# A change to a kernel

A Trainium2 kernel in Tile for eight cores. Each change is traced through the code before it is run; then its result is given, and at the end why.

## The inputs

From the reference program:

~~~python
D_MODEL = 1024
BATCH = 1
SEQ = 512
DEPTH = 2
N_A = DEPTH // 2
N_B = DEPTH - N_A
DIFF_HEADS = 8
DIFF_HEAD_DIM = 64
DIFF_V_DIM = 2 * DIFF_HEAD_DIM
DIFF_QK_WIDTH = DIFF_HEADS * 2 * DIFF_HEAD_DIM
DIFF_V_WIDTH = DIFF_HEADS * DIFF_V_DIM
MLA_HEADS = 8
MLA_NOPE = 128
MLA_ROPE = 64
MLA_V = 128
Q_LORA = 384
KV_LORA = 256
D_FF = 4 * D_MODEL
ROPE_THETA = 10000.0
EPS = 1e-6
SUBLN_EPS = 1e-5
Q_BLOCK = 128
kernel_name = "yoco_diffattn_mla_hybrid"
_drawn_inputs = setup_float32
def setup_float32(seed: int = 0) -> dict:
    key = jax.random.key(0)
    ks = jax.random.split(key, 24)
    return {
        "x": jax.random.normal(ks[0], (BATCH, SEQ, D_MODEL), jnp.float32),
        "attn_norm_g": _g(ks[1], (DEPTH, D_MODEL)),
        "w_qkv_a": _w(ks[2], (N_A, D_MODEL, 2 * DIFF_QK_WIDTH + DIFF_V_WIDTH), D_MODEL),
        "lambda_q1": 0.1 * jax.random.normal(ks[3], (N_A, DIFF_HEAD_DIM), jnp.float32),
        "lambda_k1": 0.1 * jax.random.normal(ks[4], (N_A, DIFF_HEAD_DIM), jnp.float32),
        "lambda_q2": 0.1 * jax.random.normal(ks[5], (N_A, DIFF_HEAD_DIM), jnp.float32),
        "lambda_k2": 0.1 * jax.random.normal(ks[6], (N_A, DIFF_HEAD_DIM), jnp.float32),
        "subln_g": _g(ks[7], (N_A, DIFF_V_DIM)),
        "w_o_a": _w(ks[8], (N_A, DIFF_V_WIDTH, D_MODEL), DIFF_V_WIDTH),
        "kv_in_norm_g": _g(ks[9], (D_MODEL,)),
        "w_dkv": _w(ks[10], (D_MODEL, KV_LORA + MLA_ROPE), D_MODEL),
        "kv_norm_g": _g(ks[11], (KV_LORA,)),
        "w_ukv": _w(ks[12], (KV_LORA, MLA_HEADS * (MLA_NOPE + MLA_V)), KV_LORA),
        "w_dq": _w(ks[13], (N_B, D_MODEL, Q_LORA), D_MODEL),
        "q_norm_g": _g(ks[14], (N_B, Q_LORA)),
        "w_uq": _w(ks[15], (N_B, Q_LORA, MLA_HEADS * (MLA_NOPE + MLA_ROPE)), Q_LORA),
        "w_o_b": _w(ks[16], (N_B, MLA_HEADS * MLA_V, D_MODEL), MLA_HEADS * MLA_V),
        "mlp_norm_g": _g(ks[17], (DEPTH, D_MODEL)),
        "w_up": _w(ks[18], (DEPTH, D_MODEL, D_FF), D_MODEL),
        "w_down": _w(ks[19], (DEPTH, D_FF, D_MODEL), D_FF),
        "final_norm_g": _g(ks[20], (D_MODEL,)),
    }
def setup_float32(seed=0):
    import zlib
    import numpy as np
    out = dict(_drawn_inputs(seed))
    spreads = {}
    factors = {'lambda_q1': 2.863,
     'lambda_q2': 8.0,
     'subln_g': 3.788,
     'kv_in_norm_g': 8.0,
     'kv_norm_g': 8.0,
     'q_norm_g': 8.0,
     'mlp_norm_g': 2.678,
     'final_norm_g': 2.941}
    for name, (base, spread) in spreads.items():
        noise = np.random.default_rng([zlib.crc32(name.encode()), seed]).standard_normal(out[name].shape)
        drawn = base * np.exp(spread * noise) if base else spread * noise
        out[name] = __import__('jax').numpy.asarray(drawn.astype(out[name].dtype))
    for name, factor in factors.items():
        out[name] = (out[name] * factor).astype(out[name].dtype)
    return out
def setup_inputs():
    return {k: jnp.asarray(v).astype(jnp.bfloat16) for k, v in setup_float32(0).items()}
~~~

## The kernel

This version passes the check below. Parts that the changes do not touch are left out, as marked.

~~~python
import math
import numpy as np
import ml_dtypes
import concourse.bass as bass
from concourse.masks import make_identity
from concourse import mybir
F16 = mybir.dt.float16
F32 = mybir.dt.float32
BF = mybir.dt.bfloat16
AF = mybir.ActivationFunctionType
OP = mybir.AluOpType
AX = mybir.AxisListType
CORES = ("core_a", "core_b", "hbm")
GROUPS = [list(range(8))]
def input_shard_spec():
    return {
        "x": (None, CORES, None),
        "w_up": (None, None, CORES),
        "w_down": (None, CORES, None),
        "w_ukv": (None, CORES),
        "w_uq": (None, None, CORES),
    }
def _tables():
# ... lines 24 to 27 left out
    cs = np.concatenate([c1, c1, s1, s1], axis=0)
# ... lines 29 to 35 left out
    dup = np.tile(np.eye(64, dtype=np.float32), (2, 2))
    f16 = np.concatenate([eye, perm, 16.0 * eye, dup, cs], axis=1).astype(np.float16)
    rep4 = np.tile(np.eye(32, dtype=np.float32), (1, 4))
    sm = np.concatenate([c1, s1, rep4], axis=1).astype(np.float16)
    mask = np.where(np.arange(128)[None, :] > np.arange(128)[:, None], -1e30, 0.0).astype(np.float32)
    one = np.ones((128, 128), np.float32)
    bf = np.concatenate([mask, one / 128.0], axis=1).astype(ml_dtypes.bfloat16)
    return f16, bf, sm
def kernel(tc, ins, outs):
    nc = tc.nc
    V, A, T, G, SY = nc.vector, nc.scalar, nc.tensor, nc.gpsimd, nc.sync
# ... lines 47 to 50 left out
    ET = mybir.EngineType
    EPS = 1e-6
    lam_init = 0.8 - 0.6 * math.exp(0.0)
    with tc.sbuf_pool(name="w", bufs=1) as W, tc.sbuf_pool(name="s", bufs=2) as S, \
# ... lines 55 to 57 left out
        def bank(name, dt=F32, shape=(128, 512)):
            return PB.tile(list(shape), dt, name=name, tag="bk")
        def small(name, shape=(128, 512), dt=F32):
            return PM.tile(list(shape), dt, name=name, tag="sm")
        def after(dma, comp):
            tc.add_manual_dep(dma.ins if hasattr(dma, "ins") else dma, comp.ins.name if hasattr(comp, "ins") else comp.name,
                              mybir.DependencyInfo(mybir.DependencyClass.Sync, mybir.DependencyReason.DATA),
                              reason="keep bulk loads away from the exchanges")
        xo = W.tile([64, 1024], BF, name="xo")
        pid = SY.partition_id()
        A.dma_start(xo[:], ins["x"][0])
        gA = W.tile([16, 128], BF, name="gA")
        A.dma_start(gA[:], ins["attn_norm_g"][:, :].rearrange("l (k p) -> (l k) p", p=128))
        smt = W.tile([32, 1152], F16, name="smt")
        A.dma_start(smt[:], sm_d[:, :])
        eyeb_t = W.tile([128, 128], BF, name="eyeb_t")
        make_identity(nc, eyeb_t[:])
        wq = W.tile([128, 8, 3, 128], BF, name="wq")
        def load_wq(j):
            return SY.dma_start(wq[:, :, j, :],
                                ins["w_qkv_a"][0, :, bass.ds(pid * 128 + 1024 * j, 128)]
                                .rearrange("(k p) c -> p k c", p=128))
        tf = W.tile([128, 1024], F16, name="tf")
        tbf = W.tile([128, 256], BF, name="tbf")
        load_wq(0)
        load_wq(1)
        gB = W.tile([38, 128], BF, name="gB")
        rows = {}
        r0 = 0
        lq = W.tile([128, 4, 64], BF, name="lq")
        wo = [W.tile([128, 8, 1024], BF, name="wo0", tag="wo"), None]
        wup = [W.tile([128, 8, 512], BF, name=f"wup{l}") for l in range(2)]
        wdn = [W.tile([128, 4, 1024], BF, name=f"wdn{l}") for l in range(2)]
        wdkv = W.tile([128, 8, 384], BF, name="wdkv")
        wdq = W.tile([128, 8, 384], BF, name="wdq")
        wukv = W.tile([128, 2, 256], BF, name="wukv")
        wuq = W.tile([128, 3, 256], BF, name="wuq")
        cso = W.tile([128, 64], F16, name="cso")
        def load_wo(l, key, h):
            v = ins[key].rearrange("l (h p) d -> p (l h) d", p=128)
            return SY.dma_start(wo[l][:, 4 * h:4 * h + 4, :], v[:, 4 * h:4 * h + 4, :])
        def load_up(l, h):
            v = ins["w_up"][l].rearrange("(k p) c -> p k c", p=128)
            return SY.dma_start(wup[l][:, 4 * h:4 * h + 4, :], v[:, 4 * h:4 * h + 4, :])
        def load_dn(l, h):
            v = ins["w_down"][l].rearrange("(k p) c -> p k c", p=128)
            return SY.dma_start(wdn[l][:, 2 * h:2 * h + 2, :], v[:, 2 * h:2 * h + 2, :])
        def load_rest(mm):
            nonlocal r0
            after(load_wq(2), mm)
            SY.dma_start(tf[:, 0:256], f16_d[:, 0:256])
            SY.dma_start(tbf[:], bf_d[:, :])
            load_wo(0, "w_o_a", 0)
            for i, nme in enumerate(["lambda_q1", "lambda_k1", "lambda_q2", "lambda_k2"]):
                SY.dma_start(lq[:, i, :], ins[nme][0:1, :].to_broadcast([128, 64]))
            for key, ap, n in (("mlp", ins["mlp_norm_g"][:, :].rearrange("l (k p) -> (l k) p", p=128), 16),
                               ("kvin", ins["kv_in_norm_g"][:].rearrange("(k p) -> k p", p=128), 8),
                               ("fin", ins["final_norm_g"][:].rearrange("(k p) -> k p", p=128), 8),
                               ("kvn", ins["kv_norm_g"][:].rearrange("(k p) -> k p", p=128), 2),
                               ("qn", ins["q_norm_g"][:, :].rearrange("l (k p) -> (l k) p", p=128), 3),
                               ("sub", ins["subln_g"][:, :], 1)):
                SY.dma_start(gB[r0:r0 + n, :], ap)
                rows[key] = (r0, n)
                r0 += n
            load_wo(0, "w_o_a", 1)
            SY.dma_start(tf[:, 256:1024], f16_d[:, 256:1024])
            SY.dma_start(cso[:], f16_d[:, bass.ds(pid * 64 + 512, 64)])
            for h in range(2):
                load_up(0, h)
            for h in range(2):
                load_dn(0, h)
        eye16f, perm = tf[:, 0:128], tf[:, 128:256]
        eyex16, dup, cs = tf[:, 256:384], tf[:, 384:512], tf[:, 512:1024]
        maskb, one128b = tbf[:, 0:128], tbf[:, 128:256]
        eyeb = eyeb_t[:]
        zer = W.tile([128, 512], BF, name="zer")
        V.memset(zer[:], 0.0)
        A.preload_act_table_set("natural_log_exp_and_others")
        epst = W.tile([128, 3], F32, name="epst")
# ... lines 137 to 139 left out
        oneb_t = W.tile([128, 128], BF, name="oneb_t")
        V.memset(oneb_t[:], 1.0)
        oneb = oneb_t[:]
        one16 = W.tile([1, 1], F16, name="one16")
        V.memset(one16[:], 1.0)
        def warm(n, cols=512):
            dm = bank("dm")
            for _ in range(n):
                T.matmul(dm[:, 0:cols], zer[:, 0:128], zer[:, 0:cols], start=True, stop=True)
        def rsqrt(out, in_, e, bias=0.0):
            n = in_.shape[-1]
            ln = S.tile([128, 256], F32, name="ln")
            A.activation(ln[:, 0:n], in_, AF.Ln, bias=epst[:, e:e + 1])
            A.activation(out, ln[:, 0:n], AF.Exp, scale=-0.5, bias=bias)
# ... lines 154 to 156 left out
        gTA = W.tile([128, 16], F32, name="gTA")
        V.tensor_copy(gTA[:], g_ps[:])
        PIECES = [(0, 2), (4, 6), (2, 4), (6, 8)]
        XP = [(0, 2), (2, 5), (5, 8)]
        xR = [W.tile([128, hi - lo, 512], F16, name=f"xR{lo}") for lo, hi in XP]
        rx = W.tile([128, 8, 64], F16, name="rx")
        YP = [(0, 2), (2, 4), (4, 6), (6, 7), (7, 8)]
        oR = [W.tile([128, 8, 64], F16, name=f"oR{l}") for l in range(2)]
        hR = [[W.tile([128, 8, (hi - lo) * 64], F16, name=f"hR{l}{lo}") for lo, hi in PIECES] for l in range(2)]
        rR = [W.tile([128, 8, 64], F32, name=f"rR{l}") for l in range(2)]
        yR = [[W.tile([128, 8, (hi - lo) * 64], F16, name=f"yR{l}{lo}") for lo, hi in YP] for l in range(2)]
        cRk = W.tile([128, 3, 512], F16, name="cRk")
        cRq = W.tile([128, 3, 512], F16, name="cRq")
        fR = [W.tile([128, 8, 256], BF, name=f"fR{h}") for h in range(2)]
        shared = [t[:] for t in oR + rR + fR + [cRk, cRq, rx] + xR] + [t[:] for l in hR + yR for t in l]
        with tc.collective(replica_groups=GROUPS, shared_outs=shared, sems=32) as cc:
            sems = iter(cc.sems)
            def bcast(dst, src, **pat):
                s = next(sems)
                inc = cc.remote_dma_broadcast_einops(dst[:], src, remote_sem=s, **pat)
                cc.wait_inc(s, inc, acquire=[dst[:]])
            def stats(sq, st):
                for k in range(8):
                    T.matmul(st, oneb, sq[:, k * 64:(k + 1) * 64], start=(k == 0), stop=(k == 7))
            xop = [bank("xop", BF, (128, 4, 64)) for _ in range(2)]
            xgo = W.tile([128, 8, 64], F16, name="xgo", tag="hn")
            xoT = W.tile([128, 512], BF, name="xoT")
            sqx = W.tile([128, 512], BF, name="sqx", tag="sqm")
# ... lines 185 to 198 left out
            rxo = W.tile([128, 64], F16, name="rxo")
            rsqrt(rxo[:], stx[:, 0:64], 0)
            csp = [bank("csp") for _ in range(2)]
# ... lines 202 to 210 left out
            cosr = W.tile([128, 512], F16, name="cosr")
            sinr = W.tile([128, 512], F16, name="sinr")
            z = [bank(f"z{j}") for j in range(2)]
            rs0 = W.tile([128, 4], F32, name="rs0")
# ... lines 215 to 227 left out
            qr = W.tile([128, 512], F16, name="qr")
            kr = W.tile([128, 512], F16, name="kr")
            zt = {}
            for j in (1, 0):
                za = S.tile([128, 512], F16, name="za")
                zb = S.tile([128, 512], F16, name="zb")
                if j == 1:
                    zz = z[j][:]
                else:
                    zc = W.tile([128, 512], F16, name="zc", tag="sqm")
# ... lines 238 to 242 left out
            v_sb = W.tile([128, 4, 128], F16, name="v_sb")
            def rope_out(j, dst, sc):
                zo = bank("zo")
                T.matmul(zo[:], eye16f, zt[j][0][:], start=True, stop=False)
                T.matmul(zo[:], perm, zt[j][1][:], start=False, stop=True)
                A.activation(dst[:], zo[:], AF.Copy, scale=sc)
            def vblock(b):
                for k in range(8):
                    T.matmul(vp[:, b, :], xk[k][:, b * 128:(b + 1) * 128], wq[:, k, 2, :],
                             start=(k == 0), stop=(k == 7))
            warm(3)
            rope_out(1, kr, 1.0)
            vp = bank("vp", F32, (128, 4, 128))
            vblock(0)
            rope_out(0, qr, 0.125)
            for b in range(1, 4):
                vblock(b)
            for b in range(4):
                A.activation(v_sb[:, b, :], vp[:, b, :], AF.Copy, scale=rs0[:, b:b + 1])
            gB_ps = small("gB_ps", (128, 38), BF)
            gTB = W.tile([128, 38], F32, name="gTB")
            def gain(key, lo=0, n=None):
                s, cnt = rows[key]
                n = cnt if n is None else n
                return gTB[:, s + lo:s + lo + n]
            gsub = W.tile([128, 1], F32, name="gsub")
            lp = W.tile([128, 2, 64], F32, name="lp")
            ls = W.tile([128, 2], F32, name="ls")
            le = W.tile([128, 2], F32, name="le")
            nlam = W.tile([128, 1], F32, name="nlam")
            def gain_ops():
                V.tensor_copy(gTB[:], gB_ps[:])
                V.tensor_scalar(gsub[:], gain("sub"), 1.0 - lam_init, None, OP.mult)
            p_t = {i: (i + 1) * 128 for i in range(4)}
            class Attn:
                def __init__(self, ncomp, sp, ap, scores, v, ob, tag):
                    self.n, self.sp, self.ap, self.scores, self.v, self.ob = ncomp, sp, ap, scores, v, ob
                    self.l = W.tile([128, 4, 2], F32, name="l" + tag)
                    self.nm = W.tile([128, 4, 2], F32, name="nm" + tag)
                    self.r = W.tile([128, 4, 2], F32, name="r" + tag)
                    self.p = [W.tile([128, 2, p_t[i]], F16, name=f"p{i}{tag}", tag=f"p{i}") for i in range(4)]
                    self.dg = [W.tile([128, 2, 128], F16, name=f"dgs{i}{tag}", tag=f"dgs{i}") for i in range(4)]
                    self.at = [W.tile([128, p_t[i]], F16, name=f"at{i}{tag}", tag=f"at{i}") for i in range(4)]
                def S(self, i):
                    for c in range(self.n):
                        self.scores(c, self.sp[i][c], i, p_t[i])
                    for c in range(self.n):
                        T.matmul(self.sp[i][c][:, p_t[i] - 128:p_t[i]], eyeb, maskb, start=False, stop=True,
                                 skip_group_check=True)
                def mx(self, i):
                    for c in range(self.n):
                        V.tensor_reduce(self.nm[:, i, c:c + 1], self.sp[i][c], AX.X, OP.max, negate=True)
                def ex(self, i):
                    for c in range(self.n):
                        A.activation(self.p[i][:, c, :], self.sp[i][c], AF.Exp, bias=self.nm[:, i, c:c + 1],
                                     accum_out=self.l[:, i, c:c + 1])
                def rec(self, i):
                    n = self.n
                    V.reciprocal(self.r[:, i, 0:n], self.l[:, i, 0:n])
                    self.dgs(i)
                def dgs(self, i):
                    n = self.n
                    V.tensor_scalar(self.dg[i][:, 0, :], eye16f, self.r[:, i, 0:1], None, OP.mult)
                    if n == 2:
                        V.tensor_scalar(self.dg[i][:, 1, :], eye16f, self.r[:, i, 1:2], nlam[:], OP.mult, OP.mult)
                def tr(self, i):
                    self.ap[i] = bank("ap")[:, 0:p_t[i]]
                    for kb in range(i + 1):
                        for c in range(self.n):
                            T.matmul(self.ap[i][:, kb * 128:(kb + 1) * 128], self.p[i][:, c, kb * 128:(kb + 1) * 128],
                                     self.dg[i][:, c, :], start=(c == 0), stop=(c == self.n - 1))
                def ev(self, i, eng):
                    if eng is A:
                        A.activation(self.at[i][:], self.ap[i], AF.Copy)
                    else:
                        V.tensor_copy(self.at[i][:], self.ap[i])
                def pv(self, i):
                    ob = self.ob[i // 2][:, (i % 2) * 128:(i % 2 + 1) * 128]
                    for kb in range(i + 1):
                        T.matmul(ob, self.v[:, kb, :],
                                 self.at[i][:, kb * 128:(kb + 1) * 128], start=(kb == 0), stop=(kb == i))
            onT = W.tile([128, 512], F16, name="onT", tag="onT")
            def s_diff(c, sp, i, n):
                T.matmul(sp, qr[c * 64:(c + 1) * 64, i * 128:(i + 1) * 128], kr[c * 64:(c + 1) * 64, 0:n],
                         start=True, stop=False, skip_group_check=True)
# ... lines 328 to 330 left out
            sp[0] = [t[:, 256:384] for t in t10]
            a1 = Attn(2, sp, {}, s_diff, v_sb, None, "d")
            for i in (3, 2, 1, 0):
                a1.S(i)
            T.transpose(gB_ps[:], gB[:], eyeb[0:38, 0:38])
            warm(7)
# ... lines 337 to 341 left out
            a1.mx(0)
            V.tensor_tensor(lp[:], lq[:, 0:4:2, :], lq[:, 1:4:2, :], OP.mult)
            V.tensor_reduce(ls[:], lp[:], AX.X, OP.add)
            A.activation(le[:], ls[:], AF.Exp)
            a1.ex(1)
            a1.ex(0)
            V.tensor_tensor(nlam[:], le[:, 1:2], le[:, 0:1], OP.subtract)
            V.reciprocal(a1.r[:, 3, :], a1.l[:, 3, :])
            V.tensor_scalar(nlam[:], nlam[:], lam_init, None, OP.subtract)
            a1.dgs(3)
            a1.rec(2)
            a1.tr(3)
            a1.ev(3, A)
            a1.tr(2)
            a1.rec(1)
            a1.ev(2, V)
# ... lines 358 to 362 left out
            a1.tr(0)
            a1.pv(2)
            osq = W.tile([128, 512], BF, name="osq")
            orr = W.tile([128, 512], F32, name="orr")
            def subln_a(h):
                sl = slice(h * 256, (h + 1) * 256)
                A.activation(osq[:, sl], a1.ob[h][:, 0:256], AF.Square)
            def subln_b(h):
                sl = slice(h * 256, (h + 1) * 256)
                ost = bank("ost")
                T.matmul(ost[:, 0:256], one128b, osq[:, sl], start=True, stop=True)
                lnt = S.tile([128, 256], F32, name="ln")
                A.activation(lnt[:], ost[:, 0:256], AF.Ln, bias=epst[:, 1:2])
                return lambda: A.activation(orr[:, sl], lnt[:], AF.Exp, scale=-0.5)
            def subln_c(h):
                sl = slice(h * 256, (h + 1) * 256)
                V.scalar_tensor_tensor(onT[:, sl], a1.ob[h][:, 0:256], gsub[:], orr[:, sl], OP.mult, OP.mult)
# ... lines 380 to 388 left out
            gain_ops()
# ... lines 390 to 400 left out
            def layer(l, gate, mid, post):
                sq = W.tile([128, 512], BF, name=f"sqm{l}", tag="sqm")
                hn = W.tile([128, 512], F16, name=f"hn{l}", tag="hn")
# ... lines 404 to 419 left out
                def up_mm(f, pi, gated):
                    lo, hi = PIECES[pi]
                    for k in range(lo, hi):
                        mm = T.matmul(ups[f][:].rearrange("p (r t) -> p r t", r=8),
                                      wup[l][:, k, f * 128:(f + 1) * 128],
                                      hR[l][pi][:, :, (k - lo) * 64:(k - lo + 1) * 64],
                                      start=(k == 0), stop=(pi == 3 and k == hi - 1))
                        if gated and k == lo:
                            gate(pi, mm)
# ... lines 429 to 432 left out
                rp = W.tile([128, 64], F32, name=f"rp{l}", tag="rp")
# ... lines 434 to 440 left out
                act = [W.tile([128, 512], F16, name=f"act{l}{f}", tag=f"act{f}") for f in range(4)]
                rv = rR[l][:].rearrange("p r t -> p (r t)")
                for f in range(4):
                    t = S.tile([128, 512], F16, name="relu")
                    V.scalar_tensor_tensor(t[:], ups[f][:], 0.0, rv, OP.max, OP.mult)
                    A.activation(act[f][:], t[:], AF.Square, scale=0.25)
                def y_out(q, lo, c0, n, src, eng):
                    dst = y_t[q][:, :, c0, :] if n == 8 else y_t[q][:, lo:lo + n, c0, :]
                    if eng is A:
                        A.activation(dst, src.rearrange("p (s t) -> p s t", s=n), AF.Copy)
                    else:
                        V.tensor_copy(dst, src.rearrange("p (s t) -> p s t", s=n))
                mid(0)
                y_t = []
                for q, (lo, hi) in enumerate(YP):
                    n = hi - lo
                    y_t.append(W.tile([128, 8, n, 64], F16, name=f"y{l}{q}", tag=f"y{q}"))
                    yp = [bank("yp") for _ in range(2)]
                    def dn(c, f, cs, out):
                        T.matmul(out, wdn[l][:, f, (lo + c) * 128:(lo + c + 1) * 128], act[f][:, cs],
                                 start=(f == 0), stop=(f == 3), skip_group_check=True)
# ... lines 462 to 487 left out
            def gate0(pi, mm):
                if pi == 0:
                    after(SY.dma_start(wdkv[:, :, 0:320], ins["w_dkv"].rearrange("(k p) c -> p k c", p=128)), mm)
                    return
                wo[1] = W.tile([128, 8, 1024], BF, name="wo1")
                d = [SY.dma_start(wdq[:], ins["w_dq"][0].rearrange("(k p) c -> p k c", p=128)),
                     SY.dma_start(wukv[:], ins["w_ukv"].rearrange("(k p) c -> p k c", p=128)),
                     SY.dma_start(wuq[:, :, 0:192], ins["w_uq"][0].rearrange("(k p) c -> p k c", p=128)),
                     load_wo(1, "w_o_b", 0)]
                after(d[0], mm)
            wukvg, wuqg = wukv[:].bitcast(F16), wuq[:].bitcast(F16)
            def rotate0(step):
                if step == 0:
                    G.tensor_scalar(wdkv[:, :, 320:352], wdkv[:, :, 288:320], -1.0, None, OP.mult)
                    G.tensor_copy(wdkv[:, :, 352:384], wdkv[:, :, 256:288])
                if step == 2:
                    G.tensor_scalar(wuq[:, :, 192:224], wuq[:, :, 160:192], -1.0, None, OP.mult)
                    G.tensor_copy(wuq[:, :, 224:256], wuq[:, :, 128:160])
                if step == 3:
                    for k in range(2):
                        V.tensor_scalar(wukvg[:, k, :], wukv[:, k, :], gain("kvn", k, 1), None, OP.mult)
                    for k in range(3):
                        V.tensor_scalar(wuqg[:, k, :], wuq[:, k, :], gain("qn", k, 1), None, OP.mult)
            hk = W.tile([128, 8, 64], F16, name="hk")
            hq = W.tile([128, 8, 64], F16, name="hq")
            sq2 = W.tile([128, 512], BF, name="sq2", tag="sqm")
            cpt = []
            JK = [(0, wdkv, 0), (1, wdkv, 128), (2, wdkv, 256)]
            JQ = [(0, wdq, 0), (1, wdq, 128), (2, wdq, 256)]
            def cp_mm(t, js, src, ks):
                for k in ks:
                    for j, wt, lo in js:
                        T.matmul(t[:, j, :], wt[:, k, lo:lo + 128], src[:, k, :], start=(k == 0 and j == 0),
                                 stop=(k == 7), skip_group_check=True)
            def post0(b):
# ... lines 523 to 525 left out
                A.activation(sq2[:, b * 256:(b + 1) * 256], h[b][:, 0:256], AF.Square, scale=1.0 / 32.0)
                V.tensor_tensor(hq[:, sl, :], hv[b],
                                gTA[:, 8 + 4 * b:12 + 4 * b].unsqueeze(2).to_broadcast([128, 4, 64]), OP.mult)
                def pe():
                    if b == 0:
                        cpt.append(bank("cpk", F32, (128, 3, 64)))
                        cpt.append(bank("cpq", F32, (128, 3, 64)))
                        cp_mm(cpt[0], JK, hk, range(0, 4))
                return pe
# ... lines 535 to 537 left out
            st0, st1, st2 = bank("st0"), bank("st1"), bank("st2")
            kps = small("kps")
            rp2 = W.tile([128, 64], F32, name="rp2", tag="rp")
            csq = W.tile([128, 5, 64], BF, name="csq")
            crs = W.tile([128, 2, 64], F32, name="crs")
            kk = W.tile([128, 64], F16, name="kk")
            cnk = W.tile([128, 3, 64], F16, name="cnk")
            cnq = W.tile([128, 3, 64], F16, name="cnq")
            def more(st, lo, n, last):
                for j in range(lo, lo + n):
                    T.matmul(st[:, 0:64], oneb, csq[:, j, :], start=False, stop=(j == lo + n - 1),
                             skip_group_check=True)
            def open_stats(st):
                for k in range(8):
                    T.matmul(st[:, 0:64], oneb, sq2[:, k * 64:(k + 1) * 64], start=(k == 0), stop=False,
                             skip_group_check=True)
# ... lines 554 to 556 left out
            open_stats(st1)
            more(st1, 0, 2, True)
            T.matmul(kps[:, 0:64], dup, kk[:], start=True, stop=True)
            cp_mm(cq, JQ, hq, range(0, 8))
            open_stats(st2)
            rsqrt(crs[:, 0, :], st1[:, 0:64], 0, epst[:, 2:3])
            rsqrt(rp2[:], st0[:, 0:64], 0)
            A.activation(csq[:, 2:5, :], cq[:], AF.Square, scale=1000.0 * 384.0 ** -0.5)
            V.tensor_tensor(cnk[:, 0:2, :], ck[:, 0:2, :], crs[:, 0, :].unsqueeze(1).to_broadcast([128, 2, 64]), OP.mult)
            V.tensor_tensor(cnk[:, 2, :], kps[:, 0:64], rp2[:], OP.mult)
            bcast(cRk, cnk[:], repeat="R p j t -> S p j (R t)")
            more(st2, 2, 3, True)
            rsqrt(crs[:, 1, :], st2[:, 0:64], 0, epst[:, 2:3])
            V.tensor_tensor(cnq[:], cq[:], crs[:, 1, :].unsqueeze(1).to_broadcast([128, 3, 64]), OP.mult)
            bcast(cRq, cnq[:], repeat="R p j t -> S p j (R t)")
            warm(3)
# ... lines 573 to 576 left out
            kn = W.tile([128, 512], F16, name="kn")
            A.activation(kn[:], knp[:], AF.Copy)
# ... lines 579 to 583 left out
            v2 = W.tile([128, 4, 128], F16, name="v2")
            V.tensor_copy(v2[:], v2p[:])
            qr2 = W.tile([128, 512], F16, name="qr2")
            qn = W.tile([128, 512], F16, name="qn")
            for hh in (1, 0):
                sl = slice(hh * 256, (hh + 1) * 256)
                qnp = bank("qnp")
                for k in range(3):
                    T.matmul(qnp[:, 0:256], wuqg[:, k, 0:128], cRq[:, k, sl], start=(k == 0), stop=(k == 2))
                A.activation(qn[:, sl], qnp[:, 0:256], AF.Copy, scale=sc)
                qrp = bank("qrp")
                for k in range(3):
                    T.matmul(qrp[:, 0:256], wuqg[:, k, 128:256], cRq[:, k, sl], start=(k == 0), stop=(k == 2))
                V.scalar_tensor_tensor(qr2[:, sl], qrp[:, 0:256], sc, cs[:, sl], OP.mult, OP.mult)
            d = [load_wo(1, "w_o_b", 1), load_up(1, 0), load_up(1, 1)]
            after(d[0], mm1)
            def s_mla(c, sp, i, n):
                T.matmul(sp, qn[:, i * 128:(i + 1) * 128], kn[:, 0:n], start=True, stop=False, skip_group_check=True)
                T.matmul(sp, qr2[:, i * 128:(i + 1) * 128], cRk[:, 2, 0:n], start=False, stop=False,
                         skip_group_check=True)
            a2 = Attn(1, {i: [bank("spm")[:, 0:p_t[i]]] for i in (3, 2, 1, 0)}, {}, s_mla, v2, None, "m")
            for i in (3, 2, 1, 0):
                a2.S(i)
            for i in (3, 2, 1):
# ... lines 608 to 617 left out
            a2.ev(2, V)
# ... lines 619 to 621 left out
            a2.tr(0)
            a2.ev(0, V)
            o2T = W.tile([128, 512], F16, name="o2T", tag="onT")
            a2.ob = {1: bank("ob1m")}
            a2.pv(3)
            a2.pv(2)
            A.activation(o2T[:, 256:512], a2.ob[1][:, 0:256], AF.Copy)
            a2.ob[0] = bank("ob0m")
            a2.pv(1)
            a2.pv(0)
            A.activation(o2T[:, 0:256], a2.ob[0][:, 0:256], AF.Copy)
            bcast(oR[1], o2T[:], rearrange="R p (S t) -> S p R t")
            warm(3)
            hf = W.tile([128, 8, 64], F16, name="hf", tag="hn")
            sq4 = W.tile([128, 512], BF, name="sq4", tag="sqm")
# ... lines 637 to 645 left out
                def pe():
                    for cb in range(4 * b, 4 * b + 4):
                        for hh in range(2):
                            T.matmul(fin[1][hh * 64:(hh + 1) * 64, 0:1], sq4[:, cb * 64:(cb + 1) * 64], oneb[:, 0:1],
                                     start=(cb == 0), stop=(cb == 7), skip_group_check=True)
                    for cb in range(4 * b, 4 * b + 4):
                        T.transpose(fin[0][b * 64:(b + 1) * 64, (cb % 4) * 128:(cb % 4 + 1) * 128], hf[:, cb, :], eye16f)
                return pe
            def gate1(pi, mm):
                if pi == 0:
                    after(load_dn(1, 0), mm)
                    load_dn(1, 1)
            layer(1, gate1, lambda _: None, post1)
            fp, stf = fin
            rf = W.tile([128, 1], F32, name="rf")
            rsqrt(rf[:], stf[:, 0:1], 0)
            fs = W.tile([128, 512], BF, name="fs")
# ... lines 663 to 671 left out
~~~

## The check

Each version is built for the chip and then run in the instruction-level simulator with its race detector on. The run must end, and the outputs must be finite and agree with the reference within bounds. A version can fail by a data race, a semaphore race, a deadlock, NaN or inf, wrong values, a read of memory that it has not written, or a refusal by the build. The simulator fills memory that was never written with NaN and refuses most reads of bytes that still belong to an earlier tile. Tile gives a tile its slot at its first write; tiles of one tag take their slots in the order in which the code first writes them, while other ready work may be reordered; a deadlock over slots is found when the kernel is built.

## Change 1, to the kernel above

~~~diff
--- before.py
+++ after.py
@@ -103,22 +103,10 @@
             v = ins["w_down"][l].rearrange("(k p) c -> p k c", p=128)
             return SY.dma_start(wdn[l][:, 2 * h:2 * h + 2, :], v[:, 2 * h:2 * h + 2, :])
         def load_rest(mm):
-            nonlocal r0
             after(load_wq(2), mm)
             SY.dma_start(tf[:, 0:256], f16_d[:, 0:256])
             SY.dma_start(tbf[:], bf_d[:, :])
             load_wo(0, "w_o_a", 0)
-            for i, nme in enumerate(["lambda_q1", "lambda_k1", "lambda_q2", "lambda_k2"]):
-                SY.dma_start(lq[:, i, :], ins[nme][0:1, :].to_broadcast([128, 64]))
-            for key, ap, n in (("mlp", ins["mlp_norm_g"][:, :].rearrange("l (k p) -> (l k) p", p=128), 16),
-                               ("kvin", ins["kv_in_norm_g"][:].rearrange("(k p) -> k p", p=128), 8),
-                               ("fin", ins["final_norm_g"][:].rearrange("(k p) -> k p", p=128), 8),
-                               ("kvn", ins["kv_norm_g"][:].rearrange("(k p) -> k p", p=128), 2),
-                               ("qn", ins["q_norm_g"][:, :].rearrange("l (k p) -> (l k) p", p=128), 3),
-                               ("sub", ins["subln_g"][:, :], 1)):
-                SY.dma_start(gB[r0:r0 + n, :], ap)
-                rows[key] = (r0, n)
-                r0 += n
             load_wo(0, "w_o_a", 1)
             SY.dma_start(tf[:, 256:1024], f16_d[:, 256:1024])
             SY.dma_start(cso[:], f16_d[:, bass.ds(pid * 64 + 512, 64)])
@@ -165,11 +153,12 @@
         hR = [[W.tile([128, 8, (hi - lo) * 64], F16, name=f"hR{l}{lo}") for lo, hi in PIECES] for l in range(2)]
         rR = [W.tile([128, 8, 64], F32, name=f"rR{l}") for l in range(2)]
         yR = [[W.tile([128, 8, (hi - lo) * 64], F16, name=f"yR{l}{lo}") for lo, hi in YP] for l in range(2)]
-        cRk = W.tile([128, 3, 512], F16, name="cRk")
-        cRq = W.tile([128, 3, 512], F16, name="cRq")
+        cRk = W.tile([128, 2, 512], F16, name="cRk")
+        cRq = W.tile([128, 4, 512], F16, name="cRq")
+        rC = W.tile([128, 2, 512], F16, name="rC")
         fR = [W.tile([128, 8, 256], BF, name=f"fR{h}") for h in range(2)]
-        shared = [t[:] for t in oR + rR + fR + [cRk, cRq, rx] + xR] + [t[:] for l in hR + yR for t in l]
-        with tc.collective(replica_groups=GROUPS, shared_outs=shared, sems=32) as cc:
+        shared = [t[:] for t in oR + rR + fR + [cRk, cRq, rC, rx] + xR] + [t[:] for l in hR + yR for t in l]
+        with tc.collective(replica_groups=GROUPS, shared_outs=shared, sems=34) as cc:
             sems = iter(cc.sems)
             def bcast(dst, src, **pat):
                 s = next(sems)
@@ -198,6 +187,17 @@
                     warm(2)
             rxo = W.tile([128, 64], F16, name="rxo")
             rsqrt(rxo[:], stx[:, 0:64], 0)
+            for i, nme in enumerate(["lambda_q1", "lambda_k1", "lambda_q2", "lambda_k2"]):
+                A.dma_start(lq[:, i, :], ins[nme][0:1, :].to_broadcast([128, 64]))
+            for key, ap, n in (("mlp", ins["mlp_norm_g"][:, :].rearrange("l (k p) -> (l k) p", p=128), 16),
+                               ("kvin", ins["kv_in_norm_g"][:].rearrange("(k p) -> k p", p=128), 8),
+                               ("fin", ins["final_norm_g"][:].rearrange("(k p) -> k p", p=128), 8),
+                               ("kvn", ins["kv_norm_g"][:].rearrange("(k p) -> k p", p=128), 2),
+                               ("qn", ins["q_norm_g"][:, :].rearrange("l (k p) -> (l k) p", p=128), 3),
+                               ("sub", ins["subln_g"][:, :], 1)):
+                A.dma_start(gB[r0:r0 + n, :], ap)
+                rows[key] = (r0, n)
+                r0 += n
             csp = [bank("csp") for _ in range(2)]
             for i in range(2):
                 T.matmul(csp[i][:], smt[:, 1024:1152], smt[:, i * 512:(i + 1) * 512], start=True, stop=True)
@@ -225,8 +225,23 @@
             V.tensor_tensor(cosr[:], csp[0][:], rxv, OP.mult)
             V.tensor_tensor(sinr[:], csp[1][:], rxv, OP.mult)
             V.tensor_copy(rs0[:], rsp[:])
-            qr = W.tile([128, 512], F16, name="qr")
-            kr = W.tile([128, 512], F16, name="kr")
+            gB_ps = small("gB_ps", (128, 38), BF)
+            T.transpose(gB_ps[:], gB[:], eyeb[0:38, 0:38])
+            gTB = W.tile([128, 38], F32, name="gTB")
+            def gain(key, lo=0, n=None):
+                s, cnt = rows[key]
+                n = cnt if n is None else n
+                return gTB[:, s + lo:s + lo + n]
+            gsub = W.tile([128, 1], F32, name="gsub")
+            lp = W.tile([128, 2, 64], F32, name="lp")
+            ls = W.tile([128, 2], F32, name="ls")
+            le = W.tile([128, 2], F32, name="le")
+            nlam = W.tile([128, 1], F32, name="nlam")
+            V.tensor_tensor(lp[:], lq[:, 0:4:2, :], lq[:, 1:4:2, :], OP.mult)
+            V.tensor_reduce(ls[:], lp[:], AX.X, OP.add)
+            A.activation(le[:], ls[:], AF.Exp)
+            qr = W.tile([128, 512], F16, name="qr", tag="qr")
+            kr = W.tile([128, 512], F16, name="kr", tag="kr")
             zt = {}
             for j in (1, 0):
                 za = S.tile([128, 512], F16, name="za")
@@ -240,7 +255,7 @@
                 V.tensor_tensor(za[:], zz, cosr[:], OP.mult)
                 V.tensor_tensor(zb[:], zz, sinr[:], OP.mult)
                 zt[j] = (za, zb)
-            v_sb = W.tile([128, 4, 128], F16, name="v_sb")
+            v_sb = W.tile([128, 4, 128], F16, name="v_sb", tag="v")
             def rope_out(j, dst, sc):
                 zo = bank("zo")
                 T.matmul(zo[:], eye16f, zt[j][0][:], start=True, stop=False)
@@ -250,32 +265,22 @@
                 for k in range(8):
                     T.matmul(vp[:, b, :], xk[k][:, b * 128:(b + 1) * 128], wq[:, k, 2, :],
                              start=(k == 0), stop=(k == 7))
-            warm(3)
+            V.tensor_tensor(nlam[:], le[:, 1:2], le[:, 0:1], OP.subtract)
+            V.tensor_scalar(nlam[:], nlam[:], lam_init, None, OP.subtract)
+            V.tensor_copy(gTB[:], gB_ps[:])
+            V.tensor_scalar(gsub[:], gain("sub"), 1.0 - lam_init, None, OP.mult)
+            warm(2)
             rope_out(1, kr, 1.0)
+            rope_out(0, qr, 0.125)
             vp = bank("vp", F32, (128, 4, 128))
-            vblock(0)
-            rope_out(0, qr, 0.125)
-            for b in range(1, 4):
+            for b in range(3):
                 vblock(b)
-            for b in range(4):
+            for b in range(3):
                 A.activation(v_sb[:, b, :], vp[:, b, :], AF.Copy, scale=rs0[:, b:b + 1])
-            gB_ps = small("gB_ps", (128, 38), BF)
-            gTB = W.tile([128, 38], F32, name="gTB")
-            def gain(key, lo=0, n=None):
-                s, cnt = rows[key]
-                n = cnt if n is None else n
-                return gTB[:, s + lo:s + lo + n]
-            gsub = W.tile([128, 1], F32, name="gsub")
-            lp = W.tile([128, 2, 64], F32, name="lp")
-            ls = W.tile([128, 2], F32, name="ls")
-            le = W.tile([128, 2], F32, name="le")
-            nlam = W.tile([128, 1], F32, name="nlam")
-            def gain_ops():
-                V.tensor_copy(gTB[:], gB_ps[:])
-                V.tensor_scalar(gsub[:], gain("sub"), 1.0 - lam_init, None, OP.mult)
             p_t = {i: (i + 1) * 128 for i in range(4)}
             class Attn:
-                def __init__(self, ncomp, sp, ap, scores, v, ob, tag):
+                def __init__(self, ncomp, sp, ap, scores, v, ob, tag, qs=None):
+                    self.qs = qs
                     self.n, self.sp, self.ap, self.scores, self.v, self.ob = ncomp, sp, ap, scores, v, ob
                     self.l = W.tile([128, 4, 2], F32, name="l" + tag)
                     self.nm = W.tile([128, 4, 2], F32, name="nm" + tag)
@@ -284,17 +289,25 @@
                     self.dg = [W.tile([128, 2, 128], F16, name=f"dgs{i}{tag}", tag=f"dgs{i}") for i in range(4)]
                     self.at = [W.tile([128, p_t[i]], F16, name=f"at{i}{tag}", tag=f"at{i}") for i in range(4)]
                 def S(self, i):
+                    def mask(c):
+                        T.matmul(self.sp[i][c][:, p_t[i] - 128:p_t[i]], eyeb, maskb, start=False, stop=True,
+                                 skip_group_check=True)
                     for c in range(self.n):
                         self.scores(c, self.sp[i][c], i, p_t[i])
+                        if i == 0:
+                            mask(c)
                     for c in range(self.n):
-                        T.matmul(self.sp[i][c][:, p_t[i] - 128:p_t[i]], eyeb, maskb, start=False, stop=True,
-                                 skip_group_check=True)
+                        if i:
+                            mask(c)
                 def mx(self, i):
                     for c in range(self.n):
                         V.tensor_reduce(self.nm[:, i, c:c + 1], self.sp[i][c], AX.X, OP.max, negate=True)
+                    if self.qs is not None:
+                        V.tensor_tensor(self.nm[:, i, 0:1], self.nm[:, i, 0:1], self.qs[:, i:i + 1], OP.mult)
                 def ex(self, i):
                     for c in range(self.n):
                         A.activation(self.p[i][:, c, :], self.sp[i][c], AF.Exp, bias=self.nm[:, i, c:c + 1],
+                                     scale=1.0 if self.qs is None else self.qs[:, i:i + 1],
                                      accum_out=self.l[:, i, c:c + 1])
                 def rec(self, i):
                     n = self.n
@@ -328,40 +341,36 @@
             sp = {3: [bank("sp3")[:] for _ in range(2)], 2: [bank("sp2")[:, 0:384] for _ in range(2)]}
             t10 = [bank("sp10") for _ in range(2)]
             sp[1] = [t[:, 0:256] for t in t10]
-            sp[0] = [t[:, 256:384] for t in t10]
+            t0 = small("sp0")
+            sp[0] = [t0[:, c * 128:(c + 1) * 128] for c in range(2)]
             a1 = Attn(2, sp, {}, s_diff, v_sb, None, "d")
             for i in (3, 2, 1, 0):
                 a1.S(i)
-            T.transpose(gB_ps[:], gB[:], eyeb[0:38, 0:38])
-            warm(7)
+            vblock(3)
+            warm(5)
             a1.mx(3)
             a1.ex(3)
             a1.mx(2)
             a1.ex(2)
             a1.mx(1)
+            a1.ex(1)
+            a1.rec(3)
+            a1.tr(3)
             a1.mx(0)
-            V.tensor_tensor(lp[:], lq[:, 0:4:2, :], lq[:, 1:4:2, :], OP.mult)
-            V.tensor_reduce(ls[:], lp[:], AX.X, OP.add)
-            A.activation(le[:], ls[:], AF.Exp)
-            a1.ex(1)
             a1.ex(0)
-            V.tensor_tensor(nlam[:], le[:, 1:2], le[:, 0:1], OP.subtract)
-            V.reciprocal(a1.r[:, 3, :], a1.l[:, 3, :])
-            V.tensor_scalar(nlam[:], nlam[:], lam_init, None, OP.subtract)
-            a1.dgs(3)
             a1.rec(2)
-            a1.tr(3)
-            a1.ev(3, A)
+            V.tensor_scalar(v_sb[:, 3, :], vp[:, 3, :], rs0[:, 3:4], None, OP.mult)
+            a1.ev(3, V)
             a1.tr(2)
+            a1.ev(2, A)
             a1.rec(1)
-            a1.ev(2, V)
             a1.tr(1)
             a1.ev(1, A)
             a1.rec(0)
             a1.ob = {1: bank("ob1")}
             a1.pv(3)
+            a1.pv(2)
             a1.tr(0)
-            a1.pv(2)
             osq = W.tile([128, 512], BF, name="osq")
             orr = W.tile([128, 512], F32, name="orr")
             def subln_a(h):
@@ -386,7 +395,6 @@
             subln_a(0)
             fin1()
             warm(1)
-            gain_ops()
             fin0 = subln_b(0)
             fin0()
             subln_c(1)
@@ -523,87 +531,93 @@
                 sl = slice(4 * b, 4 * b + 4)
                 V.tensor_tensor(hk[:, sl, :], hv[b],
                                 gain("kvin", 4 * b, 4).unsqueeze(2).to_broadcast([128, 4, 64]), OP.mult)
-                A.activation(sq2[:, b * 256:(b + 1) * 256], h[b][:, 0:256], AF.Square, scale=1.0 / 32.0)
+                if b == 1:
+                    A.activation(sq2[:, 256:512], h[1][:, 0:256], AF.Square, scale=1.0 / 32.0)
                 V.tensor_tensor(hq[:, sl, :], hv[b],
                                 gTA[:, 8 + 4 * b:12 + 4 * b].unsqueeze(2).to_broadcast([128, 4, 64]), OP.mult)
+                if b == 0:
+                    A.activation(sq2[:, 0:256], h[0][:, 0:256], AF.Square, scale=1.0 / 32.0)
                 def pe():
                     if b == 0:
                         cpt.append(bank("cpk", F32, (128, 3, 64)))
                         cpt.append(bank("cpq", F32, (128, 3, 64)))
                         cp_mm(cpt[0], JK, hk, range(0, 4))
+                        cp_mm(cpt[1], JQ, hq, range(0, 4))
                 return pe
             layer(0, gate0, rotate0, post0)
             ck, cq = cpt
             cp_mm(ck, JK, hk, range(4, 8))
-            st0, st1, st2 = bank("st0"), bank("st1"), bank("st2")
+            st0, stc = bank("st0"), bank("stc")
             kps = small("kps")
             rp2 = W.tile([128, 64], F32, name="rp2", tag="rp")
             csq = W.tile([128, 5, 64], BF, name="csq")
-            crs = W.tile([128, 2, 64], F32, name="crs")
             kk = W.tile([128, 64], F16, name="kk")
-            cnk = W.tile([128, 3, 64], F16, name="cnk")
-            cnq = W.tile([128, 3, 64], F16, name="cnq")
-            def more(st, lo, n, last):
-                for j in range(lo, lo + n):
-                    T.matmul(st[:, 0:64], oneb, csq[:, j, :], start=False, stop=(j == lo + n - 1),
-                             skip_group_check=True)
-            def open_stats(st):
-                for k in range(8):
-                    T.matmul(st[:, 0:64], oneb, sq2[:, k * 64:(k + 1) * 64], start=(k == 0), stop=False,
-                             skip_group_check=True)
+            cnk = W.tile([128, 2, 64], F16, name="cnk")
+            cnq = W.tile([128, 4, 64], F16, name="cnq")
+            crx = W.tile([128, 2, 64], F16, name="crx")
+            A.activation(cnk[:], ck[:, 0:2, :], AF.Copy)
+            bcast(cRk, cnk[:], repeat="R p j t -> S p j (R t)")
             A.activation(csq[:, 0:2, :], ck[:, 0:2, :], AF.Square, scale=1000.0 / 16.0)
             V.tensor_tensor(kk[:], ck[:, 2, :], cso[:], OP.mult)
             stats(sq2, st0[:, 0:64])
-            open_stats(st1)
-            more(st1, 0, 2, True)
+            cp_mm(cq, JQ, hq, range(4, 8))
             T.matmul(kps[:, 0:64], dup, kk[:], start=True, stop=True)
-            cp_mm(cq, JQ, hq, range(0, 8))
-            open_stats(st2)
-            rsqrt(crs[:, 0, :], st1[:, 0:64], 0, epst[:, 2:3])
+            V.tensor_copy(cnq[:, 0:3, :], cq[:])
             rsqrt(rp2[:], st0[:, 0:64], 0)
             A.activation(csq[:, 2:5, :], cq[:], AF.Square, scale=1000.0 * 384.0 ** -0.5)
-            V.tensor_tensor(cnk[:, 0:2, :], ck[:, 0:2, :], crs[:, 0, :].unsqueeze(1).to_broadcast([128, 2, 64]), OP.mult)
-            V.tensor_tensor(cnk[:, 2, :], kps[:, 0:64], rp2[:], OP.mult)
-            bcast(cRk, cnk[:], repeat="R p j t -> S p j (R t)")
-            more(st2, 2, 3, True)
-            rsqrt(crs[:, 1, :], st2[:, 0:64], 0, epst[:, 2:3])
-            V.tensor_tensor(cnq[:], cq[:], crs[:, 1, :].unsqueeze(1).to_broadcast([128, 3, 64]), OP.mult)
+            V.tensor_tensor(cnq[:, 3, :], kps[:, 0:64], rp2[:], OP.mult)
             bcast(cRq, cnq[:], repeat="R p j t -> S p j (R t)")
-            warm(3)
+            for g, lo, n in ((0, 0, 2), (1, 2, 3)):
+                for k in range(8):
+                    T.matmul(stc[:, g * 64:(g + 1) * 64], oneb, sq2[:, k * 64:(k + 1) * 64], start=(g == 0 and k == 0),
+                             stop=False, skip_group_check=True)
+                for j in range(lo, lo + n):
+                    T.matmul(stc[:, g * 64:(g + 1) * 64], oneb, csq[:, j, :], start=False, stop=(j == lo + n - 1),
+                             skip_group_check=True)
+            rsqrt(crx[:].rearrange("p g t -> p (g t)"), stc[:, 0:128], 0, epst[:, 2:3])
+            bcast(rC, crx[:], repeat="R p j t -> S p j (R t)")
+            warm(2)
             sc = 192.0 ** -0.5
             knp = bank("knp")
             for k in range(2):
                 mm1 = T.matmul(knp[:], wukvg[:, k, 0:128], cRk[:, k, :], start=(k == 0), stop=(k == 1))
-            kn = W.tile([128, 512], F16, name="kn")
-            A.activation(kn[:], knp[:], AF.Copy)
             v2p = bank("v2p", F32, (128, 4, 128))
             for b in range(4):
                 for k in range(2):
                     T.matmul(v2p[:, b, :], cRk[:, k, b * 128:(b + 1) * 128], wukvg[:, k, 128:256],
                              start=(k == 0), stop=(k == 1))
-            v2 = W.tile([128, 4, 128], F16, name="v2")
-            V.tensor_copy(v2[:], v2p[:])
-            qr2 = W.tile([128, 512], F16, name="qr2")
-            qn = W.tile([128, 512], F16, name="qn")
-            for hh in (1, 0):
-                sl = slice(hh * 256, (hh + 1) * 256)
-                qnp = bank("qnp")
-                for k in range(3):
-                    T.matmul(qnp[:, 0:256], wuqg[:, k, 0:128], cRq[:, k, sl], start=(k == 0), stop=(k == 2))
-                A.activation(qn[:, sl], qnp[:, 0:256], AF.Copy, scale=sc)
-                qrp = bank("qrp")
-                for k in range(3):
-                    T.matmul(qrp[:, 0:256], wuqg[:, k, 128:256], cRq[:, k, sl], start=(k == 0), stop=(k == 2))
-                V.scalar_tensor_tensor(qr2[:, sl], qrp[:, 0:256], sc, cs[:, sl], OP.mult, OP.mult)
             d = [load_wo(1, "w_o_b", 1), load_up(1, 0), load_up(1, 1)]
             after(d[0], mm1)
+            qr2 = W.tile([128, 512], F16, name="qr2")
+            qn = W.tile([128, 512], F16, name="qn", tag="qr")
+            kn = W.tile([128, 512], F16, name="kn", tag="kr")
+            v2 = W.tile([128, 4, 128], F16, name="v2", tag="v")
+            qnp, qrp = bank("qnp"), bank("qrp")
+            for k in range(3):
+                T.matmul(qnp[:], wuqg[:, k, 0:128], cRq[:, k, :], start=(k == 0), stop=(k == 2))
+            A.activation(qn[:], qnp[:], AF.Copy)
+            for k in range(3):
+                T.matmul(qrp[:], wuqg[:, k, 128:256], cRq[:, k, :], start=(k == 0), stop=(k == 2))
+            V.tensor_tensor(qr2[:], qrp[:], cs, OP.mult)
+            rcp = small("rcp", (128, 8))
+            for g in range(2):
+                for b in range(4):
+                    T.matmul(rcp[:, 4 * g + b:4 * g + b + 1], rC[0:1, g, b * 128:(b + 1) * 128], one16[:],
+                             start=True, stop=True)
+            rcc = W.tile([128, 8], F32, name="rcc")
+            V.tensor_tensor(kn[:], knp[:], rC[:, 0, :], OP.mult)
+            A.activation(rcc[:, 4:8], rcp[:, 4:8], AF.Copy, scale=sc)
+            A.activation(rcc[:, 0:4], rcp[:, 0:4], AF.Copy)
+            for b in range(4):
+                A.activation(v2[:, b, :], v2p[:, b, :], AF.Copy, scale=rcc[:, b:b + 1])
             def s_mla(c, sp, i, n):
                 T.matmul(sp, qn[:, i * 128:(i + 1) * 128], kn[:, 0:n], start=True, stop=False, skip_group_check=True)
-                T.matmul(sp, qr2[:, i * 128:(i + 1) * 128], cRk[:, 2, 0:n], start=False, stop=False,
+                T.matmul(sp, qr2[:, i * 128:(i + 1) * 128], cRq[:, 3, 0:n], start=False, stop=False,
                          skip_group_check=True)
-            a2 = Attn(1, {i: [bank("spm")[:, 0:p_t[i]]] for i in (3, 2, 1, 0)}, {}, s_mla, v2, None, "m")
+            a2 = Attn(1, {i: [bank("spm")[:, 0:p_t[i]]] for i in (3, 2, 1, 0)}, {}, s_mla, v2, None, "m", qs=rcc[:, 4:8])
             for i in (3, 2, 1, 0):
                 a2.S(i)
+            warm(3)
             for i in (3, 2, 1):
                 a2.mx(i)
                 a2.ex(i)
@@ -615,21 +629,20 @@
             a2.ev(3, A)
             a2.tr(2)
             a2.rec(1)
-            a2.ev(2, V)
             a2.tr(1)
             a2.ev(1, A)
             a2.rec(0)
+            a2.ev(2, V)
             a2.tr(0)
             a2.ev(0, V)
             o2T = W.tile([128, 512], F16, name="o2T", tag="onT")
-            a2.ob = {1: bank("ob1m")}
+            a2.ob = {1: bank("ob1m"), 0: bank("ob0m")}
             a2.pv(3)
+            a2.pv(1)
             a2.pv(2)
+            a2.pv(0)
             A.activation(o2T[:, 256:512], a2.ob[1][:, 0:256], AF.Copy)
-            a2.ob[0] = bank("ob0m")
-            a2.pv(1)
-            a2.pv(0)
-            A.activation(o2T[:, 0:256], a2.ob[0][:, 0:256], AF.Copy)
+            V.tensor_copy(o2T[:, 0:256], a2.ob[0][:, 0:256])
             bcast(oR[1], o2T[:], rearrange="R p (S t) -> S p R t")
             warm(3)
             hf = W.tile([128, 8, 64], F16, name="hf", tag="hn")
~~~

### Trace

1. The hunks, in order.
   - `load_rest` loses `nonlocal r0`, the four `lq` loads and the six `gB` loads.
   - `cRk` goes to [128,2,512], `cRq` to [128,4,512]. `rC` [128,2,512] is new and shared. `sems` goes from 32 to 34.
   - The `lq` and `gB` loads reappear on `A` after `rsqrt(rxo...)`.
   - The `gB_ps` transpose, the `gain` definitions and the lambda arithmetic move ahead of rope. `qr`, `kr` and `v_sb` get tags shared with `qn`, `kn` and `v2`.
   - `vblock(3)` moves behind the scores. `gain_ops` is inlined early.
   - `Attn` gets `qs`. For i=0 the mask follows each component, and `sp[0]` moves to one `small` tile.
   - The order of `a1` changes.
   - `post0` and the latent part change: `cp_mm` of `cq` is split, raw latents are exchanged, `stc` replaces `st1` and `st2`, and the factors travel in `rC`.
   - The MLA projections, `rcc`, and the `a2` order change.

2. Do `gB`, `lq` and `rows` have all their bytes before the first read? The row counts are 16+8+8+2+3+1 = 38, so r0 runs 0,16,24,32,34,37,38, matching `gB` [38,128]. `r0 += n` now stands in `kernel` itself, where `r0 = 0` is set, so no `nonlocal` is needed. `rows` is filled before any `gain` call. The transpose reads `gB` and the product reads `lq`, both through tile dependencies on those DMAs. `eyeb_t` is made at the start. What the loads leave behind in `load_rest` does not read either tile. Closed by `rows[key] = (r0, n)` standing above `gain`.

3. Is `nlam` or `gTB` read too early? `le` is written by the Exp, then `nlam = le1 - le0`, then `- lam_init`, the same arithmetic as earlier. `a1.rec(3)` calls `dgs(3)`, which uses `nlam` later. `gsub` reads `gTB` after `V.tensor_copy(gTB[:], gB_ps[:])`. The layer gains follow.

4. Can the small-pool move block? `gB_ps` is first written before `t0`. Its last reader is the `gTB` copy, which needs only the transpose. `t0` is released by `ex(0)`, and `kps` comes later. `rsp` is copied to `rs0` before the transpose. The pool sizes are left out, but even with one slot each release depends only on earlier work.

5. What about the `bk` banks with `vp` still open? Six score tiles become four full ones plus `t10[0:2]`, still six, and `vp` makes seven. With seven slots `dm` of `warm(5)` must take one that `ex(3)` frees. With six, `t10[1]` does too. `ex(3)` needs only S(3), `mx(3)` and earlier work, none of it behind the stalled matmul. `vp` is freed by `V.tensor_scalar(v_sb[:, 3, :], ...)`, which needs `vblock(3)`. No cycle forms.

6. `vblock(3)` has `start=True` at k=0 in `vp`, where blocks 0 to 2 are finished; the Trainium skill's PSUM page says such a start clears bits over the bank, not data. ScalarE reads of blocks 0 to 2 are serialised against the later TensorE write by Tile's bank tracking. `pv(3)` at kb=3 reads `v_sb[:,3]` after the V write; `pv(2)` stops at kb=2. This holds.

7. Now `t0` puts both components of S(0) in one bank. Columns are 0:128 and 128:256. Does the second start ruin the first group? The sequence is scores c0 (start), mask c0 (accumulates), scores c1 (start, clears bits), mask c1. Group c0 is complete before c1 starts, so its data stays. With the old order, mask c0 would have overwritten scores; `if i == 0: mask(c)` avoids exactly that.

8. Row tiles: c0 contracts partitions 0–63 and c1 partitions 64–127, so they are different row tiles, and the Trainium skill's PSUM page says two such TensorE writes into one bank × quadrant can collide. Are they adjacent? Between them stands the mask, `eyeb` by `maskb`, contracting all 128 partitions. It occupies both row halves, so c1 cannot stream beside c0 without passing the full-array matmul, and matmuls start and complete in program order. For i=3,2,1 each component keeps its own bank. The mask in between closes this, though it is the thinnest margin here.

9. The shared tags: `qr`/`qn`, `kr`/`kn`, `v_sb`/`v2` have equal shapes and dtypes. The first write of `qn` comes after the last `s_diff`, and that of `v2` after `pv` of `a1`. Space: `rC` adds 2048 bytes per partition, `cRk` and `cRq` cancel, the tags save 3072, so growth is negative.

10. Semaphores: three latent broadcasts replace two, one extra `next(sems)`. 34 exceeds 32 by two, so if the old code fit, the new one does. Each broadcast has its own semaphore and a destination written once: `cRk` from `cnk` [128,2,64], `cRq` from `cnq` [128,4,64], `rC` from `crx` [128,2,64]. The einops shapes agree.

11. `cp_mm(cpt[1], JQ, hq, range(0, 4))` runs in `pe` for b=0; hq blocks 0–3 are written by then. k=0, j=0 starts the bank, j=1,2 find clear bits and overwrite, k=4..7 continue later and stop at 7. `cpq` now holds a bank during `cp_mm(ck, JK, hk, range(4, 8))`. The `layer` lines there are partly left out and decide nothing printed.

12. `stc`: g=0 starts at k=0 and clears the bank, covering columns 0:64 with 8+2 matmuls. g=1 begins with start=False on columns 64:128, whose bits that start cleared, so k=0 overwrites, then 7+3 add. `rsqrt` covers 128 columns, within `ln` of 256. All of `cnq` is written: 0:3 by copy, 3 by the `kps` product.

13. Is the algebra intact? Before, `cnk` was ck·r. Now ck is raw, `knp` is linear in it, and `kn = knp * rC[:,0]` restores r per key column. `oneb` makes every partition of `crx` equal, so row 0 serves for `rcp`. Column 4g+b is rC[0,g,b*128:(b+1)*128] as a column. `v2` block b uses `rcc[:, b]`, key factors on token partitions. Query factors sit in 4:8 with `sc`. The rope key, formerly `cRk[:,2]`, is `cRq[:,3]` and keeps `rp2` only.

14. The softmax: scores lack r·sc. `mx` gives −max, times positive `qs[:, i]`; `ex` computes exp(qs·s − qs·max). Mask −1e30 times a small factor stays finite and gives 0. For `a1` the scale stays 1.0.

15. Can raw fp16 overflow? `cnk` is about 8·|h|, `qn` about 8·|cq|. With h around ten, these stay in hundreds to low thousands, far below 65504. `hk` already held 8·h in fp16.

16. Operand legality: `kn` and `qr2` each take one PSUM input, `rcc` is SBUF fp32, and `one16` matches `rC`'s dtype. The eight `rcp` starts clear bits only; written columns stay.

17. MLA slots: `knp`, `v2p`, `qnp`, `qrp`, then four `spm`. `knp` is freed by `kn`, `v2p` after `rcp`, which precedes S on TensorE. In `a2`, `pv(3), pv(1), pv(2), pv(0)` each finish their group before the bank's next start. `ev(2, V)` still precedes `pv(2)`.

18. No fault survives. The riskiest new access is the shared `t0` bank, closed by `if i == 0: mask(c)`. Residual doubt rests on left-out pool sizes and the builder's treatment of row tiles. The forecast is a pass.

Verdict before the run: it passes the check (chance of passing: 79 in 100).

### Result

The version failed with a data race.

~~~text
concourse.bass_interp.WorkerRaceCondition: Worker process crashed during simulation: 1 (exit code 1), 2 (exit code 1), 3 (exit code 1), 4 (exit code 1), 5 (exit code 1), 6 (exit code 1), 7 (exit code 1), 8 (exit code 1)
Worker 1 raised bass_rust.PsumBankConflict: PSUM bank conflict (core 0): PE WRITE(sp0_369) and the earlier PE WRITE(sp0_369) both use PSUM bank 7, partitions 0-31, and nothing orders them: the earlier instruction is PE instruction #186 and engine PE is only synchronized with PE instructions through #112. PSUM collision: two Tensor Engine matmuls from different row tiles (stationary operands at SBUF partitions 0 and 64, tiling mode 64x128) write the same PSUM bank quadrant (partitions 0-127 and 0-127) without ordering. The PE array runs different row tiles of one tiling mode concurrently; on tr [cut]
Prior Instruction I-397 :  PE Matmult wait:S[DVE_88]>=23 out=[dt.float32@sp0_369_set:[[512, 128], [1, 128]]] in=[dt.float16@kr_307_set:[[512, 64], [1, 128]], dt.float16@qr_306_set:[[512, 64], [1, 128]]] start_tensor_calc=True stop_tensor_calc=False tile_size=(64, 128) tile_position=(0, 0) ldweights=False  layer=timed_kernel
Current Instruction I-399 :  PE Matmult out=[dt.float32@sp0_369_set+128:[[512, 128], [1, 128]]] in=[dt.float16@kr_307_set+32768:[[512, 64], [1, 128]], dt.float16@qr_306_set+32768:[[512, 64], [1, 128]]] start_tensor_calc=True stop_tensor_calc=False tile_size=(64, 128) tile_position=(64, 0) ldweights=False  layer=timed_kernel
Prior Instruction Traceback:
File "kernel.py", line 348, in kernel
a1.S(i)
File "kernel.py", line 296, in S
self.scores(c, self.sp[i][c], i, p_t[i])
File "kernel.py", line 339, in s_diff
T.matmul(sp, qr[c * 64:(c + 1) * 64, i * 128:(i + 1) * 128], kr[c * 64:(c + 1) * 64, 0:n],
Current Instr
~~~

## Trying a fix

The message names two matmuls into `sp0_369`, bank 7. The prior one, I-397, has tile position (0, 0) and writes from column 0; the current one, I-399, has (64, 0) and writes from column 128. These are the `s_diff` products for c=0 and c=1 of `a1.S(0)`. The message is cut after "on tr". The change set this off with `sp[0] = [t0[:, c * 128:(c + 1) * 128] for c in range(2)]`, which puts both row tiles in one bank. Step 8 took the mask matmul between them for an ordering, but PE is synchronized only through #112, short of #186. A repair must give each component its own bank. `t10` already does: `t10[c]` receives only row tile c, for i=1 and i=0, besides full-array masks. Two `small` tiles would rest on a left-out pool size. `fin`, `rcp` and `stc` do not mix row tiles.

~~~diff
--- before.py
+++ after.py
@@ -342,6 +342,5 @@
             t10 = [bank("sp10") for _ in range(2)]
             sp[1] = [t[:, 0:256] for t in t10]
-            t0 = small("sp0")
-            sp[0] = [t0[:, c * 128:(c + 1) * 128] for c in range(2)]
+            sp[0] = [t[:, 256:384] for t in t10]
             a1 = Attn(2, sp, {}, s_diff, v_sb, None, "d")
             for i in (3, 2, 1, 0):
~~~

Each `t10` bank then takes one row tile, as in the passing kernel. S(1) is complete before the start of S(0) clears its bits, and columns 256:384 do not overlap 0:256. The two banks now stay held until `ex(0)`, behind `tr(3)` in the code, but the slots freed by `ex(3)` and `ex(2)` can serve `dm` and `ap`, so no deadlock is expected. The larger risk is a second fault in the rewritten MLA part, which the first one hid. Chance of passing: 80 in 100.

The patched version passed the check.

The patched version passed; it was not run on a chip. The run confirms that separate banks remove the reported conflict. The patch cures the fault: row tiles 0 and 64 no longer share a bank, and no order is added between them. It gives up the `small` tile for `sp[0]`, so `t10` stays held until `ex(0)` and i=0 again shares banks with i=1. The try said that a repair must give each component its own bank, which is too strict: a real wait between the two row tiles would meet the rule as well. The size of the pool behind `bank` is in left-out lines, so that `t10` could be held longer without a deadlock rests on the pass and not on the printed code.

## Why change 1 failed

The deciding rule is in the message and in the Trainium skill's PSUM page: TensorE writes from different row tiles of one tiling mode may not use one bank × quadrant at the same time, and software must order them. Before the change, the `sp[0]` slices of `t10` gave each component its own bank.

Whether a full-array matmul between two such writes keeps them apart on a chip was not run and stays unclear.

The trace in hindsight. Step 8 went wrong. It found the two row tiles and the shared bank, then closed with "It occupies both row halves, so c1 cannot stream beside c0 without passing the full-array matmul, and matmuls start and complete in program order." Program order was taken for separation in time. The Trainium skill's TensorE page has matmuls in strict program order and still running concurrently, about 4 ns apart, on different row tiles. No printed line waits between c0 and c1, and Tile adds nothing beyond queue order between these two TensorE writes to one bank of `t0`. The slices `qr[c * 64:(c + 1) * 64, ...]` with both outputs in `t0` showed it before the run.

Step 7 is right that the mask order protects the accumulation bits, but step 18 wrongly lets `if i == 0: mask(c)` close the collision too. Step 15 rests on assumed magnitudes, such as "h around ten", with no printed bound; the patched version's pass bears out its result for these inputs only.

To carry over. When a change packs outputs of matmuls of one tiling mode whose operands start at different partitions (here 0 and 64, so different row tiles) into the same 32-partition quadrant of one PSUM bank, require separate banks, or a real wait or an explicit drain between them; a full-array matmul in between on the same queue did not count as ordering for the checker.
